# A change to a kernel

A Trainium2 kernel in raw Bass. Each change is traced through the code before it is run; then its result is given, and at the end why.

## The inputs

From the reference program:

~~~python
D_MODEL = 1024
BATCH = 1
SEQ = 512
DEPTH = 2
DEC_BATCH = 8
DEC_SEQ = 4
PAST_LEN = 256
PAGE_SIZE = 128
N_EVEN = (DEPTH + 1) // 2
N_ODD = DEPTH // 2
A_WIDTH = D_MODEL // 4
A_KERNEL = 3
DIL_GROUPS = ((128, 1), (512, 4), (2048, 16))
N_GROUPS_B = len(DIL_GROUPS)
HEADS_PER_GROUP = 4
HEAD_DIM = 64
B_QKV = N_GROUPS_B * HEADS_PER_GROUP * HEAD_DIM
B_OUT = HEADS_PER_GROUP * HEAD_DIM
IN_COLS = 3 * A_WIDTH + 3 * B_QKV
MIX_OUT = A_WIDTH + B_OUT
C_WIDTH = D_MODEL
C_KERNEL = 31
N_EXPERT_GROUPS = 4
EXPERTS_PER_GROUP = 8
N_EXPERTS = N_EXPERT_GROUPS * EXPERTS_PER_GROUP
TOP_K_IN_GROUP = 2
D_EXPERT = D_MODEL // 4
RMS_EPS = 1e-6
LN_EPS = 1e-5
NEG_INF = -1e30
kernel_name = "hybrid_shortconv_dilated_conformer_hmoe_step"
~~~

The reference program's inputs, by name, type and shape:

~~~text
x_prompt: float32 [1, 512, 1024]
x_sample: float32 [8, 4, 1024]
state_shortconv: float32 [1, 8, 2, 256]
cache_kv_w128: float32 [1, 8, 128, 2, 4, 64]
cache_kv_w512: float32 [1, 8, 256, 2, 4, 64]
cache_kv_w2048: float32 [1, 8, 256, 2, 4, 64]
state_conformer: float32 [1, 8, 30, 1024]
g_mix: float32 [2, 1024]
g_ffn: float32 [2, 1024]
g_final: float32 [1024]
w_in: float32 [1, 1024, 3072]
conv_a_w: float32 [1, 3, 256]
w_out: float32 [1, 512, 1024]
w_pw1: float32 [1, 1024, 2048]
b_pw1: float32 [1, 2048]
dw_w: float32 [1, 31, 1024]
dw_b: float32 [1, 1024]
ln_g: float32 [1, 1024]
ln_b: float32 [1, 1024]
w_pw2: float32 [1, 1024, 1024]
b_pw2: float32 [1, 1024]
w_router_group: float32 [2, 1024, 4]
b_router_group: float32 [2, 4]
w_router_expert: float32 [2, 1024, 32]
b_router_expert: float32 [2, 32]
w_gate: float32 [2, 32, 1024, 256]
w_up: float32 [2, 32, 1024, 256]
w_down: float32 [2, 32, 256, 1024]
~~~

## The kernel

This version passes the check below. Parts that the changes do not touch are left out, as marked.

~~~python
from contextlib import ExitStack
import concourse.bass as bass
import numpy as np
from concourse import mybir
F32 = mybir.dt.float32
BF16 = mybir.dt.bfloat16
I32 = mybir.dt.int32
ALU = mybir.AluOpType
ACT = mybir.ActivationFunctionType
AX = mybir.AxisListType
P = 128
D = 1024
KD = D // P
SEQ = 512
DEC_B, DEC_T = 8, 4
SAMPLES = DEC_B * DEC_T
TOK = SEQ + SAMPLES
TILES = 5
HALF = TOK // 2
ROWS = [P, P, P, P, SAMPLES]
# ... lines 21 to 24 left out
EXPERTS = 32
EGROUPS = 4
JOB = 64
ASSIGNED = 2 * TOK
MORE = (ASSIGNED - 1) // JOB
SLOT = 6144
SLOTS = 4
# ... lines 32 to 37 stand in the diff
KOFF = [0, 128, 384]
CACHED = 448
KV = 2 * CACHED + 4 * 256
C_ID, C_TRI, C_MEAN = 0, 128, 256
# ... lines 42 to 49 left out
V_BP1, V_DWB, V_LNG, V_LNB, V_CA, V_DW = 48, 64, 72, 80, 88, 94
V_RB = V_DW + KD * CK
V_RW = V_RB + 72
V_END = V_RW + 2 * KD * 64
# ... lines 54 to 58 left out
A_YT = A_U + 2 * 514 + 2 * 48
# ... lines 60 to 70 left out
B_U = KD * TOK
B_US = B_U + KD * UP
B_C = B_US + KD * DEC_B * US
B_SIG = B_C + KD * TOK
B_WIN = B_SIG + 2 * TOK
B_STD = B_WIN + SAMPLES * CK
B_ROW = B_STD + TOK
# ... lines 78 to 93 left out
def program(nc, x_in, w_mix0, kv_in, w_out, w_pw1, w_pw2, w_moe, smalls, consts, masks, rows, st_a, st_c,
            y_out, k_out, v_out, ua_p_out, ua_s_out, uc_p_out, uc_s_out):
    ctx = ExitStack()
    with ctx:
        def sb(name, shape, dt=F32):
            return ctx.enter_context(nc.sbuf_tensor(name, shape, dt))
        def sem(name):
            return ctx.enter_context(nc.semaphore(name))
        xn_dram = nc.dram_tensor("normed_rows", (TOK, D), F32, kind="Internal").ap()
        ys_dram = nc.dram_tensor("expert_outputs", ((EXPERTS + MORE) * JOB, D), F32, kind="Internal").ap()
        ring = sb("ring", [P, SLOTS, SLOT])
        X = sb("X", [P, TILES, D])
        cst = sb("cst", [P, C_END])
        sv = sb("sv", [P, V_END])
        ar = sb("ar", [P, ARENA])
# ... lines 109 to 119 left out
        def view(off, n, pat=None, parts=P, **dims):
            a = ar[0:parts, off:off + n]
            return a.rearrange(pat, **dims) if pat else a
# ... lines 123 to 131 left out
        dense_w = [sem(f"dense_w{c}") for c in range(4)]
        later_w = [sem(f"later_w{c}") for c in range(3)]
        wout_w = sem("wout_w")
        state_a_in = sem("state_a_in")
        state_c_in = sem("state_c_in")
        row_in = sem("row_in")
        zeros_made = sem("zeros_made")
        zeros_out = sem("zeros_out")
        outs_done = sem("outs_done")
# ... lines 141 to 146 left out
        xn_ready = sem("xn_ready")
        turned = sem("turned")
        hT_ready = sem("hT_ready")
# ... lines 150 to 172 left out
        o_done = sem("o_done")
        o_kept = sem("o_kept")
        wo_done = sem("wo_done")
        x_updated = sem("x_updated")
# ... lines 177 to 182 stand in the diff
        pe_conv_kept = sem("pe_conv_kept")
        sconv_made = sem("sconv_made")
        sconv_summed = sem("sconv_summed")
        sconv_kept = sem("sconv_kept")
# ... lines 187 to 193 left out
        pw2_done = sem("pw2_done")
        spread_kept = sem("spread_kept")
        y_ready = sem("y_ready")
        class Moe:
            def __init__(self):
# ... lines 199 to 217 left out
                self.w_in = [sem(f"w_in_{u}") for u in range(MSLOTS)]
# ... lines 219 to 223 left out
                self.down_done = sem("down_done")
                self.y_kept = sem("y_kept")
                self.y_out = [sem(f"y_out_{b}") for b in range(3)]
                self.gathered = [sem(f"gathered_{q}") for q in range(2 * TILES)]
                self.all_out = sem("all_out")
                self.combined = sem("combined")
        class Further:
            def __init__(self, n):
                self.ix = sem(f"ex_ix{n}")
                self.rows = sem(f"ex_rows{n}")
# ... lines 234 to 243 left out
        moe, ex = Moe(), [Further(0), Further(1)]
# ... lines 245 to 250 left out
        uS = view(A_U + 2 * 514, 96, "p (m b t) -> p m b t", m=2, b=DEC_B)
        yT = view(A_YT, 4 * TOK, "p (m t) -> p m t", m=4)
        qz = [view(A_QZ, 384, "p (g t) -> p g t", g=3),
              ring[:, 3, R_QZ:R_QZ + 384].rearrange("p (g t) -> p g t", g=3)]
        pT = [view(A_PT, 1280), ring[:, 3, R_PT:R_PT + 1280]]
        qbd = ring[:, 2, R_QBD:R_QBD + 1536].rearrange("p (g r b c) -> p g r b c", g=3, r=2, b=DEC_B)
        ps = ring[:, 2, R_PS:R_PS + 544]
        cu = view(B_U, KD * UP, "p (k t) -> p k t", k=KD)
        cs = view(B_US, KD * DEC_B * US, "p (k b t) -> p k b t", k=KD, b=DEC_B)
        cT = view(B_C, KD * TOK, "p (k t) -> p k t", k=KD)
        sigm = view(B_SIG, 2 * TOK, "p (h t) -> p h t", h=2)
        std = view(B_STD, TOK)
        brow = view(B_ROW, D)
        win = [view(o, SAMPLES * CK, "p (b i j) -> p b i j", b=DEC_B, i=DEC_T) for o in (B_WIN, B_ROW)]
        gfin = view(M_GF, D)
        xg = [view(M_G + D * v, D) for v in range(3)]
        xt = view(M_XT, D, "p (k t) -> p k t", k=KD)
        sg = view(M_SG, P)
        av = [view(M_ACT + P * b, P) for b in range(2)]
        aT = view(M_AT, P)
        yj = [view(M_Y + 512 * b, 512) for b in range(3)]
        yg = [ring[:, q // 2, 4096 + D * (q % 2):4096 + D * (q % 2) + D] for q in range(8)] + [xg[0], xg[1]]
        xe = view(M_EX, D, parts=JOB)
# ... lines 274 to 276 left out
        def slot(u):
            return ring[:, u, :] if u < SLOTS else view(M_W + SLOT * (u - SLOTS), SLOT)
        def loads_before(n, u):
            return n * len(range(u, EXPERTS, MSLOTS))
        def over_experts(eng, body):
            body(0, True, MSLOTS)
            with eng.Fori(1, EXPERTS // MSLOTS) as it:
# ... lines 284 to 302 left out
        def wait_conv(eng, k):
            eng.wait_ge(sconv_kept, k + 1)
            if k in PE_CONV:
                eng.wait_ge(pe_conv_kept, PE_CONV.index(k) + 1)
            else:
                eng.wait_ge(conv_done, k + 1 - sum(c < k for c in PE_CONV))
# ... lines 309 to 320 left out
        def _(sp):
            sp.dma_start(cst[:, :], consts).then_inc(consts_in, 16)
            sp.dma_start(sv[:, :], smalls).then_inc(smalls_in, 16)
            for i in range(3):
                sp.wait_ge(x_in_done[i], 16)
            sp.dma_start(ring[:, 0, :], w_mix0[0]).then_inc(dense_w[0], 16)
            sp.dma_start(view(A_YT, 6 * P), masks).then_inc(masks_in, 16)
            sp.dma_start(ring[:, 1, :], w_mix0[1]).then_inc(dense_w[1], 16)
            sp.dma_start(ring[:, 2, :], w_mix0[2]).then_inc(dense_w[2], 16)
            sp.wait_ge(zeros_out, 16 * 8)
            sp.dma_start(ring[:, 3, :], w_mix0[3]).then_inc(dense_w[3], 16)
            for c, m in enumerate((6, 12, 17)):
                n = KV * (3 if c < 2 else 2)
                sp.wait_ge(proj_done, m)
                sp.dma_start(ring[:, c, 0:n], kv_in[c, :, 0:n]).then_inc(later_w[c], 16)
# ... lines 336 to 348 stand in the diff
                        sp.wait_ge(pw2_done, TILES)
                    sp.dma_start(ring[:, u, :], w_moe[n, u]).then_inc(moe.w_in[u], 16)
                sp.wait_ge(moe.xn_out, 16 * TILES * (n + 1))
                sp.wait_ge(moe.routers, n + 1)
                for u in range(SLOTS, MSLOTS):
                    sp.dma_start(slot(u), w_moe[n, u]).then_inc(moe.w_in[u], 16)
                def weights(it, jobs):
                    for u in range(jobs):
                        sp.wait_ge(moe.down_done, MSLOTS * it + (EXPERTS * n + u + 1 - MSLOTS))
                        sp.sem_inc(moe.seen, 1)
                        b = (u - 2) % MSLOTS
                        sp.wait_ge(moe.w_in[b], 16 * it + 16 * (loads_before(n, b) + (u >= 2)))
                        sp.dma_start(slot(u), w_moe[n, bass.ds(MSLOTS * it + u, 1), :, :].rearrange(
                            "a p c -> (a p) c")).then_inc(moe.w_in[u], 16)
                with sp.Fori(1, EXPERTS // MSLOTS) as it:
# ... lines 364 to 377 stand in the diff
                sp.dma_start(y_out[P * i:P * i + ROWS[i], :], view(D * i, D, parts=ROWS[i])).then_inc(outs_done, 16)
            sp.wait_ge(outs_done, 16 * (TILES + 7))
        @block.gpsimd
        def _(pool):
            nc.gpsimd.memset(ring[:, 3, 0:D], 0.0).then_inc(zeros_made, 1)
            pool.wait_ge(zeros_made, 1)
            pool.wait_ge(dense_w[1], 16)
            for t in range(8):
                o = EXPERTS * JOB + P * t
                pool.dma_start(ys_dram[o:o + P, :], ring[:, 3, 0:D]).then_inc(zeros_out, 16)
# ... lines 388 to 391 left out
            nc.gpsimd.memset(ring[:, 2, R_QBD:R_QBD + 1536], 0.0).then_inc(pool_link, 1)
            pool.wait_ge(pool_link, 2)
            made = 0
            for g in range(GROUPS):
                for r in range(2):
                    for hh in range(2):
                        for bb in range(2):
                            src = qkT[64 * hh:64 * hh + 64, 2 * g + r, SEQ:TOK].rearrange(
# ... lines 400 to 403 left out
                            nc.gpsimd.tensor_copy(dst, src).then_inc(qbd_made, 1)
# ... lines 405 to 420 left out
            def experts(n):
# ... lines 422 to 432 left out
                def further_rows(it, u):
# ... lines 434 to 437 left out
                    with pool.If(chunks > 0):
                        before = count(1)
                        with pool.Fori(0, chunks) as c:
# ... lines 441 to 446 left out
                            pool.indirect_dma_start(xe, None, xn_dram, bass.IndirectOffsetOnAxis(ixe[0:JOB, 0:1], 0)
                                                    ).then_inc(ex[n].rows, 16)
# ... lines 449 to 461 left out
                pool.wait_ge(moe.all_out, n + 1)
                for q in range(2 * TILES):
                    i, k = q // 2, q % 2
                    pool.indirect_dma_start(
                        yg[q][0:ROWS[i], :], None, ys_dram,
                        bass.IndirectOffsetOnAxis(ix[0:ROWS[i], i, k:k + 1], 0)).then_inc(moe.gathered[q], 16)
# ... lines 468 to 474 stand in the diff
                    pool.wait_ge(sconv_summed, c - 1)
                rows_ = cs[:, c, :, :]
                windows = bass.AP(rows_.tensor, rows_.offset, [rows_.ap[0], [US, DEC_B], [1, DEC_T], [1, CK]])
                taps = sv[:, V_DW + CK * c:V_DW + CK * c + CK]
                nc.gpsimd.tensor_tensor(win[c % 2], windows, bcast(taps[:, None, None, :], [P, DEC_B, DEC_T, CK]), ALU.mult
# ... lines 480 to 482 left out
        def _(act):
            for i in range(TILES):
                act.dma_start(X[0:ROWS[i], i, :], x_in[P * i:P * i + ROWS[i], :]).then_inc(x_in_done[i], 16)
            links = [0]
            def link(ins):
                links[0] += 1
                ins.then_inc(act_link, 1)
                act.wait_ge(act_link, links[0])
            def norm(call):
                act.wait_ge(stats_set, 1)
                xn = xn_of(call)
                for s, i in tiles_of(call):
                    r = ROWS[i]
                    if call % 2 and s == 0:
                        act.wait_ge(pw2_done if call == 3 else wo_done, 1)
# ... lines 498 to 506 left out
                    nc.scalar.activation(stat[0:r, 1, i:i + 1], stat[0:r, 0, i:i + 1], ACT.Sqrt, scale=1.0 / D,
                                         bias=eps[0:r, 0:1]).then_inc(root_ready, 1)
                    if call < 4:
                        act.wait_ge(inv_ready, TILES * call + s + 1)
                        nc.scalar.activation(xn[0:r, i, :], X[0:r, i, :], ACT.Copy,
                                             scale=stat[0:r, 2, i:i + 1]).then_inc(xn_ready, 1)
                    if call % 2:
                        act.wait_ge(xn_ready, TILES * call + s + 1)
                        act.dma_start(xn_dram[P * i:P * i + r, :], xn[0:r, i, :]).then_inc(moe.xn_out, 16)
            norm(0)
            for m in range(23):
                b = 2 * (m % 3)
                if m == 20:
                    act.wait_ge(ss_max, 1)
                    nc.scalar.activation(ps, ps, ACT.Exp, bias=vec[:, 0:1], accum_out=vec[:, 1:2]).then_inc(ss_exp, 1)
# ... lines 522 to 538 left out
                nc.scalar.activation(dst.rearrange("p (h t) -> p h t", h=2), psum[:, b:b + 2, 0:HALF],
                                     ACT.Copy, scale=SCALE if m < 6 else 1.0).then_inc(proj_kept, 1)
                if m == 11:
                    act.wait_ge(proj_kept, 12)
                    act.dma_start(k_out, qkT[:, 6:12, :]).then_inc(outs_done, 16)
                if m == 17:
                    act.wait_ge(proj_kept, 17)
                    act.dma_start(v_out[0:SEQ, :].rearrange("(i p) c -> p i c", p=P), vS[:, 0:4, :]
                                  ).then_inc(outs_done, 16)
                    act.dma_start(v_out[SEQ:TOK, :], vS[0:SAMPLES, 4, :]).then_inc(outs_done, 16)
            act.wait_ge(u_made, 6)
            act.dma_start(ua_p_out, uP[:, :, SEQ:SEQ + 2]).then_inc(outs_done, 16)
            act.dma_start(ua_s_out, uS[:, :, :, 4:6]).then_inc(outs_done, 16)
# ... lines 552 to 586 left out
            def experts(n):
# ... lines 588 to 598 left out
                def silu(it, u, first):
                    act.wait_ge(moe.gu_done, MSLOTS * it + (EXPERTS * n + u + 1))
                    if not first or u:
                        act.wait_ge(moe.act_ready, MSLOTS * it + (EXPERTS * n + u))
                    nc.scalar.activation(sg, psum[:, u % 2, 0:P], ACT.Silu).then_inc(moe.sg_ready, 1)
                def store(job, y, done):
                    rows = ys_dram.rearrange("(j r) c -> j r c", r=JOB)[bass.ds(job, 1), :, :].rearrange(
                        "a r c -> (a r) c")
                    for q in range(2):
                        act.dma_start(rows[:, 512 * q:512 * q + 512], y[64 * q:64 * q + 64, :]).then_inc(done, 16)
                def keep_y(it, u, first):
                    b = u % 3
                    act.wait_ge(moe.down_done, MSLOTS * it + (EXPERTS * n + u + 1))
# ... lines 612 to 614 left out
                    act.wait_ge(moe.y_kept, MSLOTS * it + (EXPERTS * n + u + 1))
# ... lines 616 to 642 left out
                if n == 1:
                    act.dma_start(gfin, rows[1:2, :].to_broadcast([P, D])).then_inc(row_in, 16)
# ... lines 645 to 647 left out
                                               for o in (EXPERTS - 1, 2 * EXPERTS - 1))
                act.wait_ge(ex[n].out, 32 * (before_last + further_chunks) + 1)
                act.sem_inc(moe.all_out, 1)
            act.wait_ge(outs_done, 16 * 5)
            norm(1)
            experts(0)
            norm(2)
            act.dma_start(brow, rows[0:1, :].to_broadcast([P, D])).then_inc(row_in, 16)
            def keep_sconv(c):
                act.wait_ge(sconv_summed, c + 1)
                out = cT[:, c, SEQ:TOK]
                nc.scalar.activation(out, out, ACT.Identity, bias=sv[:, V_DWB + c:V_DWB + c + 1]
                                     ).then_inc(sconv_kept, 1)
            def keep_pe_conv(n):
                c = PE_CONV[n]
# ... lines 663 to 668 stand in the diff
                b = 2 * ((2 * c) % 3)
                act.wait_ge(z_done, 2 * c + 1)
                if c >= 2:
# ... lines 672 to 690 stand in the diff
                nc.scalar.activation(sq[:, k, :], cT[:, k, :], ACT.Square).then_inc(squared, 1)
            act.wait_ge(var_done, 1)
            nc.scalar.activation(std.rearrange("p (h t) -> p h t", h=2), psum[:, 4:6, 0:HALF], ACT.Sqrt,
                                 bias=eps[:, 1:2]).then_inc(std_ready, 1)
            for k in range(KD):
                act.wait_ge(scaled, k + 1)
                nc.scalar.activation(cT[:, k, :], cT[:, k, :], ACT.Silu, scale=sv[:, V_LNG + k:V_LNG + k + 1],
                                     bias=sv[:, V_LNB + k:V_LNB + k + 1]).then_inc(swish_done, 1)
            act.wait_ge(outs_done, 16 * 7)
# ... lines 700 to 703 left out
        def _(dve):
            links = [0]
            def link(ins):
                links[0] += 1
                ins.then_inc(dve_link, 1)
                dve.wait_ge(dve_link, links[0])
# ... lines 710 to 716 left out
            def norm(call, update):
# ... lines 718 to 722 left out
                for s in range(TILES + 1):
# ... lines 724 to 732 left out
                    if s:
                        t = order[s - 1]
                        r = ROWS[t]
                        for h in range(2):
                            dve.wait_ge(turned, 10 * call + 2 * (s - 1) + h + 1)
                            g = sv[:, V_GAIN + 8 * call + 4 * h:V_GAIN + 8 * call + 4 * h + 4]
                            nc.vector.tensor_tensor(
                                hT[:, 4 * h:4 * h + 4, P * t:P * t + r],
                                psum[:, turn_bank(call, s - 1, h), :].rearrange("p (k t) -> p k t", k=4)[:, :, 0:r],
                                bcast(g[:, :, None], [P, 4, r]), ALU.mult).then_inc(hT_ready, 1)
# ... lines 743 to 746 left out
            for g in (1, 2):
                src = view(A_YT + 2 * P * g, 2 * P)
                o = 3 * P + 4 * P * (g - 1)
                nc.vector.tensor_copy(mb[:, o:o + 3 * P].rearrange("p (j k) -> p j k", j=3),
                                      bcast(src[:, 0:P][:, None, :], [P, 3, P])).then_inc(masks_made, 1)
                nc.vector.tensor_copy(mb[:, o + 3 * P:o + 4 * P], src[:, P:2 * P]).then_inc(masks_made, 1)
            dve.wait_ge(masks_made, 6)
            for c in range(2):
# ... lines 755 to 760 left out
                nc.vector.tensor_tensor(uP[:, c, 2:2 + HALF], psum[:, b, 0:HALF], aIn[:, c, 0:HALF],
                                        ALU.mult).then_inc(u_made, 1)
                nc.vector.tensor_tensor(uP[:, c, 2 + HALF:2 + SEQ], psum[:, b + 1, 0:SEQ - HALF],
                                        aIn[:, c, HALF:SEQ], ALU.mult).then_inc(u_made, 1)
                nc.vector.tensor_tensor(
                    uS[:, c, :, 2:6], psum[:, b + 1, SEQ - HALF:HALF].rearrange("p (b t) -> p b t", b=DEC_B),
                    aIn[:, c, SEQ:TOK].rearrange("p (b t) -> p b t", b=DEC_B), ALU.mult).then_inc(u_made, 1)
# ... lines 768 to 771 left out
            nc.vector.tensor_reduce(vec[:, 0:1], ps, AX.X, ALU.max, negate=True).then_inc(ss_max, 1)
            dve.wait_ge(ss_exp, 1)
            link(nc.vector.reciprocal(vec[:, 2:3], vec[:, 1:2]))
            nc.vector.tensor_scalar(ps, ps, vec[:, 2:3], None, ALU.mult).then_inc(ss_norm, 1)
            dve.wait_ge(u_made, 6)
            dve.wait_ge(proj_kept, 21)
            for c in range(2):
# ... lines 779 to 788 left out
                nc.vector.tensor_tensor(yT[:, c, :], yT[:, c, :], gB[:, c, :], ALU.mult).then_inc(ya_made, 1)
            dve.wait_ge(so_turned, 1)
            for r in range(2):
                for hh in range(2):
                    for bb in range(2):
                        c = P * (2 * bb + r)
                        src = psum[64 * hh:64 * hh + 64, 0, c:c + P].rearrange("p (q c) -> p q c", q=4)
# ... lines 796 to 798 left out
                        nc.vector.tensor_copy(dst, src[:, :, o:o + 4]).then_inc(so_kept, 1)
            def maxima(n):
                dve.wait_ge(s_done, n + 1)
                nc.vector.tensor_reduce(vec[:, 4 + n % 2:5 + n % 2], scores_of(n), AX.X, ALU.max, negate=True
                                        ).then_inc(max_ready, 1)
            def normalise(n):
                sc = view(A_SC + 1280 * (n % 2), P * len(key_tiles(n)))
                dve.wait_ge(exp_done, n + 1)
                link(nc.vector.reciprocal(vec[:, 8 + n % 2:9 + n % 2], vec[:, 6 + n % 2:7 + n % 2]))
                nc.vector.tensor_scalar(sc, sc, vec[:, 8 + n % 2:9 + n % 2], None, ALU.mult).then_inc(p_ready, 1)
            maxima(0)
            for n in range(16):
                normalise(n)
                if n < 15:
                    maxima(n + 1)
            def add_from_psum(call, done):
# ... lines 815 to 820 stand in the diff
                                                ).then_inc(x_updated, 1)
                        return
                    dve.wait_ge(done, s + 1)
                    nc.vector.tensor_tensor(X[0:r, i, :], X[0:r, i, :],
                                            psum[0:r, b:b + 2, :].rearrange("p b c -> p (b c)"), ALU.add
                                            ).then_inc(x_updated, 1)
                return update
            def combine(n):
                def update(i):
                    r = ROWS[i]
                    for k in range(2):
                        q = 2 * i + k
                        dve.wait_ge(moe.gathered[q], 16 * (n + 1))
                        if k:
                            dve.wait_ge(moe.combined, TILES * n + i + 1)
                        nc.vector.scalar_tensor_tensor(out=X[0:r, i, :], in0=yg[q][0:r, :],
                                                       scalar=cw[0:r, i, k:k + 1], in1=X[0:r, i, :],
# ... lines 838 to 840 left out
            def experts(n):
# ... lines 842 to 961 left out
                def keep_rows(pair, first=False):
# ... lines 963 to 965 left out
                    for h in range(2):
                        g = sv[:, V_GPK + 8 * n + 4 * h:V_GPK + 8 * n + 4 * h + 4]
                        nc.vector.tensor_tensor(
                            xt[:, 4 * h:4 * h + 4, :],
                            psum[:, 3 + 4 * h, :].rearrange("p (k t) -> p k t", k=4),
                            bcast(g[:, :, None], [P, 4, P]), ALU.mult).then_inc(moe.rows_kept, 1)
                keep_rows(0, True)
                def gate_up(it, u, first):
                    dve.wait_ge(moe.sg_ready, MSLOTS * it + (EXPERTS * n + u + 1))
                    if not first or u >= 2:
                        dve.wait_ge(moe.at_done, MSLOTS * it + (EXPERTS * n + u - 1))
                    nc.vector.tensor_tensor(av[u % 2], sg, psum[:, u % 2, P:2 * P], ALU.mult
                                            ).then_inc(moe.act_ready, 1)
                def keep_at(it, u, first):
                    dve.wait_ge(moe.at_done, MSLOTS * it + (EXPERTS * n + u + 1))
                    if not first or u:
                        dve.wait_ge(moe.down_done, MSLOTS * it + (EXPERTS * n + u))
                    nc.vector.tensor_copy(aT, psum[:, 2, 0:P]).then_inc(moe.at_kept, 1)
                def further(it, u):
# ... lines 985 to 988 left out
                    with dve.If(chunks > 0):
                        before = count(1)
                        with dve.Fori(0, chunks) as c:
                            dve.wait_ge(ex[n].turned, before + c + 2)
                            nc.vector.tensor_tensor(
                                xeT, psum[:, 7, :].rearrange("p (k t) -> p k t", k=KD),
                                bcast(sv[:, V_GPK + 8 * n:V_GPK + 8 * n + 8][:, :, None], [P, KD, JOB]), ALU.mult
                                ).then_inc(ex[n].turns_kept, 1)
                            dve.wait_ge(ex[n].sg, before + c + 1)
                            nc.vector.tensor_tensor(ave, sge, psum[:, 6, P:2 * P], ALU.mult).then_inc(ex[n].act, 1)
                            dve.wait_ge(ex[n].at, before + c + 1)
                            nc.vector.tensor_copy(aTe, psum[:, 7, 0:P]).then_inc(ex[n].atk, 1)
                def body(it, first, jobs):
                    for u in range(jobs + 1):
                        if u < jobs:
                            gate_up(it, u, first)
                        if u % 2 and jobs == MSLOTS:
                            keep_rows(3 * it + (u // 2 + 1))
                        if u:
                            keep_at(it, u - 1, first)
                            further(it, u - 1)
                over_experts(dve, body)
            dve.wait_ge(outs_done, 16 * 5)
# ... lines 1012 to 1022 stand in the diff
                dve.wait_ge(z_done, 2 * c + 2)
                dve.wait_ge(sig_ready, c + 1)
                if c == 0:
                    dve.wait_ge(pool_link, 3)
                    dve.wait_ge(state_c_in, 16)
                s = sigm[:, c % 2, :]
                link(nc.vector.scalar_tensor_tensor(out=cu[:, c, CK - 1:CK - 1 + HALF], in0=psum[:, b, 0:HALF],
                                                    scalar=ba, in1=s[:, 0:HALF], op0=ALU.add, op1=ALU.mult))
                link(nc.vector.scalar_tensor_tensor(out=cu[:, c, CK - 1 + HALF:UP], in0=psum[:, b + 1, 0:SEQ - HALF],
                                                    scalar=ba, in1=s[:, HALF:SEQ], op0=ALU.add, op1=ALU.mult))
                nc.vector.scalar_tensor_tensor(
                    out=cs[:, c, :, CK - 1:US], in1=s[:, SEQ:TOK].rearrange("p (b t) -> p b t", b=DEC_B),
                    in0=psum[:, b + 1, SEQ - HALF:HALF].rearrange("p (b t) -> p b t", b=DEC_B),
                    scalar=ba, op0=ALU.add, op1=ALU.mult).then_inc(u_ready, 1)
# ... lines 1037 to 1050 stand in the diff
            def sample_sums(c):
                dve.wait_ge(sconv_made, c + 1)
                nc.vector.tensor_reduce(cT[:, c, SEQ:TOK].rearrange("p (b t) -> p b t", b=DEC_B), win[c % 2],
                                        AX.X, ALU.add).then_inc(sconv_summed, 1)
# ... lines 1055 to 1062 left out
            for k in range(KD):
                wait_conv(dve, k)
                nc.vector.tensor_tensor(cT[:, k, :].rearrange("p (h t) -> p h t", h=2),
                                        cT[:, k, :].rearrange("p (h t) -> p h t", h=2),
                                        psum[:, 2:4, 0:HALF], ALU.subtract).then_inc(centred, 1)
            dve.wait_ge(std_ready, 1)
            link(nc.vector.reciprocal(std, std))
            dve.wait_ge(centred, KD)
# ... lines 1071 to 1076 stand in the diff
            update = combine(1)
            update(0)
            for i in range(TILES):
                r = ROWS[i]
# ... lines 1081 to 1083 left out
                link(nc.vector.reciprocal(stat[0:r, 2, i:i + 1], stat[0:r, 1, i:i + 1]))
                nc.vector.scalar_tensor_tensor(out=view(D * i, D, parts=r), in0=X[0:r, i, :],
                                               scalar=stat[0:r, 2, i:i + 1], in1=gfin[0:r, :],
                                               op0=ALU.mult, op1=ALU.mult).then_inc(y_ready, 1)
        @block.tensor
        def _(pe):
            mm, tr = nc.tensor.matmul, nc.tensor.transpose
            pe.wait_ge(consts_in, 16)
            def turn(call, s):
                i = tiles_of(call)[s][1]
                r = ROWS[i]
                pe.wait_ge(xn_ready, TILES * call + s + 1)
                for h in range(2):
                    back = 1 if call % 2 else 2
                    if s >= back:
                        pe.wait_ge(hT_ready, 10 * call + 2 * (s - back) + h + 1)
# ... lines 1100 to 1109 left out
            pe.wait_ge(hT_ready, 10)
            hT = hT_of(0)
            def sample_scores():
                pe.wait_ge(proj_kept, 17)
                pe.wait_ge(qbd_made, 24)
                for c in range(3):
                    pe.wait_ge(later_w[c], 16)
# ... lines 1117 to 1132 left out
            for m in range(23):
# ... lines 1134 to 1137 left out
                if m in (0, 6, 12, 17):
                    pe.wait_ge(dense_w[chunk], 16)
# ... lines 1140 to 1238 left out
            def project(call, src, blocks, weights, done):
                for s, i in tiles_of(call):
                    r, b = ROWS[i], 2 * (s % 3)
                    if s >= 3:
                        pe.wait_ge(x_updated, TILES * (call - 1) + s - 2)
                    if s == 0:
                        for k in range(blocks):
                            if call == 3:
                                pe.wait_ge(swish_done, k + 1)
                            for q in range(4):
                                t = mm(psum[32 * q:32 * q + 32, b, 0:256], src[:, k, SEQ:TOK],
                                       weights(k, q // 2)[:, 256 * (q % 2):256 * (q % 2) + 256],
                                       start=k == 0, stop=k == blocks - 1, tile_position=(0, 32 * q))
                    for h in range(2 if s else 0):
                        for k in range(blocks):
                            t = mm(psum[0:r, b + h, :], src[:, k, P * i:P * i + r], weights(k, h),
                                   start=k == 0, stop=k == blocks - 1)
                    t.then_inc(done, 1)
                    if s:
                        turn(call, s - 1)
                turn(call, TILES - 1)
                pe.wait_ge(hT_ready, 10 * (call + 1))
# ... lines 1261 to 1265 left out
            def experts(n):
# ... lines 1267 to 1297 left out
                def turn_rows(it, v, first=False):
                    pe.wait_ge(moe.rows_in[v % 3], 16 * it + 16 * (n * len(range(v % 3, 16, 3)) + v // 3 + 1))
                    if not first:
                        pe.wait_ge(moe.rows_kept, MSLOTS * it + (2 * v + 32 * n))
# ... lines 1302 to 1306 left out
                def gate_up(it, u, first):
                    pe.wait_ge(moe.w_in[u], 16 * it + (16 * loads_before(n, u) + 16))
                    pe.wait_ge(moe.rows_kept, MSLOTS * it + (EXPERTS * n + 2 * (u // 2) + 2))
                    if not first or u >= 2:
                        pe.wait_ge(moe.act_ready, MSLOTS * it + (EXPERTS * n + u - 1))
# ... lines 1312 to 1318 left out
                def further(it, u, last):
# ... lines 1320 to 1324 left out
                    with pe.If(chunks > 0):
                        before = count(1)
                        with pe.Fori(0, chunks) as c:
                            pe.wait_ge(moe.rows_kept, MSLOTS * it + (EXPERTS * n + 2 * min(u // 2 + 2, last)))
                            pe.wait_ge(ex[n].rows, 16 * (before + c) + 16)
# ... lines 1330 to 1350 left out
                def turn_act(it, u, first):
                    pe.wait_ge(moe.act_ready, MSLOTS * it + (EXPERTS * n + u + 1))
                    if not first or u:
                        pe.wait_ge(moe.at_kept, MSLOTS * it + (EXPERTS * n + u))
                    tr(psum[:, 2, 0:P], av[u % 2], ident).then_inc(moe.at_done, 1)
                def down(it, u, first):
                    pe.wait_ge(moe.at_kept, MSLOTS * it + (EXPERTS * n + u + 1))
                    if not first or u >= 2:
                        pe.wait_ge(moe.y_kept, MSLOTS * it + (EXPERTS * n + u - 1))
# ... lines 1360 to 1364 left out
                    t.then_inc(moe.down_done, 1)
# ... lines 1366 to 1382 left out
            pe.wait_ge(hT_ready, 30)
            hT2 = hT_of(2)
            def conv(n):
                c = PE_CONV[n]
                pe.wait_ge(u_ready, c + 1)
                pe.wait_ge(diag_made, CK * (n + 1))
                for j in range(CK):
                    t = mm(psum[:, 6 + n, :], diag(n, j), cu[:, c, j:j + SEQ], start=j == 0, stop=j == CK - 1)
                t.then_inc(pe_conv_done, 1)
            for m in range(2 * KD):
                if m == 12:
                    conv(0)
                c, gate = m // 2, m % 2 == 0
# ... lines 1396 to 1408 stand in the diff
                        t = mm(psum[:, b + h, 0:HALF], w[:, k, o:o + P], hT2[:, k, HALF * h:HALF * h + HALF],
                               start=k == 0, stop=k == KD - 1)
                t.then_inc(z_done, 1)
            conv(1)
            pe.wait_ge(u_ready, KD)
            for k in range(KD):
                wait_conv(pe, k)
                for h in range(2):
                    t = mm(psum[:, 2 + h, 0:HALF], mean_of, cT[:, k, HALF * h:HALF * h + HALF], start=k == 0,
# ... lines 1418 to 1421 left out
                for h in range(2):
                    t = mm(psum[:, 4 + h, 0:HALF], mean_of, hT2[:, k, HALF * h:HALF * h + HALF], start=k == 0,
                           stop=k == KD - 1)
            t.then_inc(var_done, 1)
# ... lines 1426 to 1432 stand in the diff
    p = np.arange(P)
    c[:, C_ID:C_ID + P] = np.eye(P)
    c[:, C_TRI:C_TRI + P] = p[:, None] < p[None, :]
    c[:, C_MEAN:C_MEAN + P] = 1.0 / D
    neg = np.float32(NEG)
    b, i = p // 16, p % 4
    cols = np.arange(CACHED)
    ok = np.zeros((P, CACHED + 96), bool)
# ... lines 1441 to 1443 left out
    new = np.arange(32)
# ... lines 1445 to 1448 left out
    c[:, C_SM:C_SM + 544] = np.where(ok, 0, neg)
# ... lines 1450 to 1467 left out
    return np.concatenate([np.where(o, 0, NEG) for o in ok], 1).astype(np.float32)
# ... lines 1469 to 1471 left out
def kernel(**inputs):
# ... lines 1473 to 1475 left out
    cat, con = np.concatenate, np.ascontiguousarray
    arrays = {}
# ... lines 1478 to 1500 left out
    moe = np.empty((2, EXPERTS, P, SLOT), np.float32)
# ... lines 1502 to 1506 left out
    arrays["w_moe"] = moe
    def col(v):
        return v.reshape(-1, P).T
    def spread(v):
        return np.broadcast_to(v.reshape(1, -1), (P, v.size))
    router = [cat([a["w_router_group"][n], a["w_router_expert"][n], np.zeros((D, 28), np.float32)], 1)
              for n in range(2)]
    arrays["smalls"] = con(cat(
        [col(a["g_mix"][0]), col(a["g_ffn"][0]), col(a["g_mix"][1]), col(a["g_ffn"][1]),
         a["g_ffn"][0].reshape(P, KD), a["g_ffn"][1].reshape(P, KD), col(a["b_pw1"][0]), col(a["dw_b"][0]),
         col(a["ln_g"][0]), col(a["ln_b"][0]),
         a["conv_a_w"][0].reshape(3, 2, P).transpose(2, 1, 0).reshape(P, 6),
         a["dw_w"][0].reshape(CK, KD, P).transpose(2, 1, 0).reshape(P, KD * CK)]
        + [spread(cat([a["b_router_group"][n], a["b_router_expert"][n]])) for n in range(2)]
        + [blocks_of(r) for r in router], 1))
    arrays["consts"] = constants()
# ... lines 1523 to 1531 stand in the diff
    program(nc, *args)
    r = run_bass_kernel_spmd(nc, [arrays], core_ids=[0]).results[0]
    y, k, v, ua_p, ua_s, uc_p, uc_s = (np.asarray(r["out_" + n]) for n in outs)
    kv = np.stack([k.transpose(2, 1, 0).reshape(TOK, 3, 4, HD), v.reshape(TOK, 3, 4, HD)], 1)
    prompt, new = kv[0:SEQ], kv[SEQ:].reshape(DEC_B, DEC_T, 2, 3, 4, HD)
    p_kv = [con(prompt[SEQ - n:, :, g])[None, None] for g, n in enumerate((128, SEQ, SEQ))]
    s_kv = [con(new[:, :, :, g])[None] for g in range(3)]
    return (y[0:SEQ].reshape(1, SEQ, D), y[SEQ:].reshape(DEC_B, DEC_T, D),
# ... lines 1540 to 1543 stand in the diff
~~~

## The check

Each version is built for the chip and then run in the instruction-level simulator with its race detector on. The run must end, and the outputs must be finite and agree with the reference within bounds. A version can fail by a data race, a semaphore race, a deadlock, NaN or inf, wrong values, a read of memory that it has not written, or a refusal by the build. The simulator fills memory that was never written with NaN and refuses most reads of bytes that still belong to an earlier tile.

## Change 1, to the kernel above

~~~diff
--- before.py
+++ after.py
@@ -32,6 +32,8 @@
 MSLOTS = SLOTS + 2
 CK = 31
 PE_CONV = (1, 4)
+DVE_CONV = tuple(c for c in range(KD) if c not in PE_CONV)
+PW1_SLOT = (2, 3, 0, 1)
 UP = SEQ + CK - 1
 US = DEC_T + CK - 1
 KEYS = [128, 256, 64]
@@ -177,6 +179,7 @@
         z_done = sem("z_done")
         sig_ready = sem("sig_ready")
         u_ready = sem("u_ready")
+        tap0_made = sem("tap0_made")
         conv_done = sem("conv_done")
         diag_made = sem("diag_made")
         pe_conv_done = sem("pe_conv_done")
@@ -336,13 +339,13 @@
             sp.wait_ge(proj_done, 23)
             sp.dma_start(ring[:, 3, 0:4096], w_out).then_inc(wout_w, 16)
             def experts(n):
-                for u in (2, 0, 1, 3) if n == 0 else (2, 3, 0, 1):
+                for u in (2, 0, 1, 3) if n == 0 else (0, 1, 2, 3):
                     if n == 0:
                         if u < 3:
                             sp.wait_ge(so_done, 1)
                         else:
                             sp.wait_ge(wo_done, TILES)
-                    elif u >= 2:
+                    elif u < 2:
                         sp.wait_ge(z_done, 2 * KD)
                         sp.wait_ge(pe_conv_done, len(PE_CONV))
                     else:
@@ -364,14 +367,17 @@
                     weights(it, MSLOTS)
                 weights(EXPERTS // MSLOTS, EXPERTS % MSLOTS)
             experts(0)
-            sp.wait_ge(moe.all_out, 1)
             for c in range(4):
-                if c == 0:
-                    sp.wait_ge(moe.gathered[2 * TILES - 1], 16)
-                sp.dma_start(ring[:, c, 0:4096], w_pw1[c]).then_inc(dense_w[c], 16)
+                sp.wait_ge(moe.down_done, EXPERTS - MSLOTS + (PW1_SLOT[c] - EXPERTS) % MSLOTS + 1)
+                sp.dma_start(ring[:, PW1_SLOT[c], 0:4096], w_pw1[c]).then_inc(dense_w[c], 16)
+            sp.wait_ge(hT_ready, 30)
+            sp.dma_start(cs[:, :, :, :], st_c).then_inc(state_c_in, 16)
             for c in range(2):
                 sp.wait_ge(z_done, 4 * (c + 1))
-                sp.dma_start(ring[:, c, 0:4096], w_pw2[c]).then_inc(later_w[c], 16)
+                sp.dma_start(ring[:, PW1_SLOT[c], 0:4096], w_pw2[c]).then_inc(later_w[c], 16)
+            sp.wait_ge(u_ready, KD)
+            sp.dma_start(uc_p_out, cu[:, :, SEQ:UP]).then_inc(outs_done, 16)
+            sp.dma_start(uc_s_out, cs[:, :, :, :]).then_inc(outs_done, 16)
             experts(1)
             for i in range(TILES):
                 sp.wait_ge(y_ready, i + 1)
@@ -468,7 +474,6 @@
             experts(0)
             pool.wait_ge(hT_ready, 30)
             nc.gpsimd.memset(cu[:, :, 0:CK - 1], 0.0).then_inc(pool_link, 1)
-            pool.dma_start(cs[:, :, :, 0:CK - 1], st_c).then_inc(state_c_in, 16)
             for c in range(KD):
                 pool.wait_ge(u_ready, c + 1)
                 if c >= 2:
@@ -663,6 +668,11 @@
                 act.wait_ge(pe_conv_done, n + 1)
                 nc.scalar.activation(cT[:, c, 0:SEQ], psum[:, 6 + n, :], ACT.Identity,
                                      bias=sv[:, V_DWB + c:V_DWB + c + 1]).then_inc(pe_conv_kept, 1)
+            def first_tap(c):
+                act.wait_ge(u_ready, c + 1)
+                nc.scalar.activation(cT[:, c, 0:SEQ], cu[:, c, 0:SEQ], ACT.Identity,
+                                     scale=sv[:, V_DW + CK * c:V_DW + CK * c + 1],
+                                     bias=sv[:, V_DWB + c:V_DWB + c + 1]).then_inc(tap0_made, 1)
             for c in range(KD):
                 if c == 6:
                     keep_pe_conv(0)
@@ -672,19 +682,19 @@
                     act.wait_ge(u_ready, c - 1)
                 nc.scalar.activation(sigm[:, c % 2, :].rearrange("p (h t) -> p h t", h=2), psum[:, b:b + 2, 0:HALF],
                                      ACT.Sigmoid, bias=sv[:, V_BP1 + 8 + c:V_BP1 + 9 + c]).then_inc(sig_ready, 1)
+                if c == 0:
+                    first_tap(c)
                 if c < 2:
                     for j in range(CK):
                         o = V_DW + CK * PE_CONV[c] + j
                         nc.scalar.activation(diag(c, j), ident, ACT.Copy, scale=sv[:, o:o + 1]).then_inc(diag_made, 1)
                 else:
                     keep_sconv(c - 2)
+                if c in DVE_CONV[1:]:
+                    first_tap(c)
             keep_sconv(6)
             keep_pe_conv(1)
             keep_sconv(7)
-            act.wait_ge(u_ready, KD)
-            act.wait_ge(state_c_in, 16)
-            act.dma_start(uc_p_out, cu[:, :, SEQ:UP]).then_inc(outs_done, 16)
-            act.dma_start(uc_s_out, cs[:, :, :, DEC_T:US]).then_inc(outs_done, 16)
             sq = hT_of(2)
             for k in range(KD):
                 act.wait_ge(centred, k + 1)
@@ -815,6 +825,8 @@
                 def update(i):
                     s = (i + 1) % TILES
                     r, b = ROWS[i], 2 * (s % 3)
+                    if call == 3:
+                        link(nc.vector.tensor_tensor(X[0:r, i, :], X[0:r, i, :], brow[0:r, :], ALU.add))
                     if s == 0:
                         dve.wait_ge(spread_kept, call // 2 + 1)
                         nc.vector.tensor_tensor(X[0:r, i, :], X[0:r, i, :], xn_of(call)[0:r, i, :], ALU.add
@@ -1012,11 +1024,6 @@
             norm(1, add_from_psum(1, wo_done))
             experts(0)
             norm(2, combine(0))
-            dve.wait_ge(xn_ready, 3 * TILES)
-            dve.wait_ge(row_in, 16)
-            for i in range(TILES):
-                r = ROWS[i]
-                link(nc.vector.tensor_tensor(X[0:r, i, :], X[0:r, i, :], brow[0:r, :], ALU.add))
             def glu(c):
                 b = 2 * ((2 * c + 1) % 3)
                 ba = sv[:, V_BP1 + c:V_BP1 + c + 1]
@@ -1037,14 +1044,12 @@
             def conv(c):
                 dve.wait_ge(u_ready, c + 1)
                 out = cT[:, c, 0:SEQ]
-                for j in range(CK):
+                dve.wait_ge(tap0_made, DVE_CONV.index(c) + 1)
+                for j in range(1, CK):
                     w = sv[:, V_DW + CK * c + j:V_DW + CK * c + j + 1]
                     src = cu[:, c, j:j + SEQ]
-                    if j == 0:
-                        t = nc.vector.tensor_scalar(out, src, w, sv[:, V_DWB + c:V_DWB + c + 1], ALU.mult, ALU.add)
-                    else:
-                        t = nc.vector.scalar_tensor_tensor(out=out, in0=src, scalar=w, in1=out,
-                                                           op0=ALU.mult, op1=ALU.add)
+                    t = nc.vector.scalar_tensor_tensor(out=out, in0=src, scalar=w, in1=out,
+                                                       op0=ALU.mult, op1=ALU.add)
                     if j < CK - 1:
                         link(t)
                 t.then_inc(conv_done, 1)
@@ -1071,6 +1076,7 @@
             for k in range(KD):
                 nc.vector.tensor_tensor(cT[:, k, :], cT[:, k, :], std, ALU.mult).then_inc(scaled, 1)
             dve.wait_ge(outs_done, 16 * 7)
+            dve.wait_ge(row_in, 16)
             norm(3, add_from_psum(3, pw2_done))
             experts(1)
             dve.wait_ge(row_in, 32)
@@ -1396,13 +1402,14 @@
                 b = 2 * (m % 3)
                 if m % 4 == 0:
                     pe.wait_ge(dense_w[m // 4], 32)
+                slot1 = PW1_SLOT[m // 4]
                 if m >= 3:
                     p = m - 3
                     if p % 2 == 0:
                         pe.wait_ge(sig_ready, p // 2 + 1)
                     else:
                         pe.wait_ge(u_ready, p // 2 + 1)
-                w = ring[:, m // 4, 0:4096].rearrange("p (k c) -> p k c", k=KD)
+                w = ring[:, slot1, 0:4096].rearrange("p (k c) -> p k c", k=KD)
                 o = (256 if gate else 0) + P * (c % 2)
                 for h in range(2):
                     for k in range(KD):
@@ -1426,7 +1433,7 @@
             stay_warm(10, 6)
             for c in range(2):
                 pe.wait_ge(later_w[c], 32)
-            project(3, cT, KD, lambda k, h: ring[:, h, 512 * k:512 * k + 512], pw2_done)
+            project(3, cT, KD, lambda k, h: ring[:, PW1_SLOT[h], 512 * k:512 * k + 512], pw2_done)
             experts(1)
 def constants():
     c = np.zeros((P, C_END), np.float32)
@@ -1523,9 +1530,10 @@
     arrays["masks"] = prompt_masks()
     arrays["rows"] = np.stack([a["b_pw2"][0], a["g_final"]])
     arrays["st_a"] = con(a["state_shortconv"][0].reshape(DEC_B, 2, 2, P).transpose(3, 2, 0, 1))
-    arrays["st_c"] = con(a["state_conformer"][0].reshape(DEC_B, CK - 1, KD, P).transpose(3, 2, 0, 1))
+    arrays["st_c"] = np.pad(a["state_conformer"][0].reshape(DEC_B, CK - 1, KD, P).transpose(3, 2, 0, 1),
+                            ((0, 0), (0, 0), (0, 0), (0, DEC_T)))
     outs = {"y": (TOK, D), "k": (P, 6, TOK), "v": (TOK, 768), "ua_p": (P, 2, 2), "ua_s": (P, 2, DEC_B, 2),
-            "uc_p": (P, KD, CK - 1), "uc_s": (P, KD, DEC_B, CK - 1)}
+            "uc_p": (P, KD, CK - 1), "uc_s": (P, KD, DEC_B, US)}
     nc = bacc.Bacc("TRN2", target_bir_lowering=False, num_devices=1)
     args = [nc.dram_tensor(n, v.shape, F32, kind="ExternalInput").ap() for n, v in arrays.items()]
     args += [nc.dram_tensor("out_" + n, s, F32, kind="ExternalOutput").ap() for n, s in outs.items()]
@@ -1540,4 +1548,4 @@
             con(ua_p.transpose(2, 1, 0)).reshape(1, 1, 2, 256), *p_kv,
             con(uc_p.transpose(2, 1, 0)).reshape(1, 1, CK - 1, D),
             con(ua_s.transpose(2, 3, 1, 0)).reshape(1, DEC_B, 2, 256), *s_kv,
-            con(uc_s.transpose(2, 3, 1, 0)).reshape(1, DEC_B, CK - 1, D))
+            con(uc_s[..., DEC_T:].transpose(2, 3, 1, 0)).reshape(1, DEC_B, CK - 1, D))
~~~

### Trace

1. The hunks in order.
- Constants: DVE_CONV = (0, 2, 3, 5, 6, 7) and PW1_SLOT = (2, 3, 0, 1).
- New semaphore tap0_made.
- SP `experts(1)`: the order and waits of ring slots 0 to 3.
- SP between the experts: w_pw1 goes to slots 2, 3, 0, 1 on down_done; st_c is loaded by SP over all of cs; w_pw2 goes to slots 2, 3; uc_p_out and uc_s_out are issued by SP.
- Pool: the st_c DMA is removed.
- ACT: `first_tap` is added and the uc output DMAs are removed.
- DVE: the b_pw2 add over `brow` and its `row_in` wait leave the place before `glu`; the add enters `update` for call 3 and the wait moves before `norm(3)`.
- DVE `conv` starts at j = 1.
- PE: w_pw1 and w_pw2 are read through PW1_SLOT.
- Host: st_c is padded, uc_s is US wide and sliced on return.

2. Is w_pw1 loaded over expert weights still in use? The wait is `EXPERTS - MSLOTS + (PW1_SLOT[c] - EXPERTS) % MSLOTS + 1`, with MSLOTS = 6. Slot 2 gives 26 + 0 + 1 = 27, slot 3 gives 28, slot 0 gives 26 + 4 + 1 = 31, and slot 1 gives 32. Expert e sits in slot e % 6, so the last users are 26, 27, 30 and 31, whose down_done counts are 27, 28, 31 and 32. These agree. The overflow rows of `further` also read the weights. The running reload in `weights` frees a slot by the same down_done rule, but the place of `further` relative to `down` in PE's body is left out, so this stays unproved on the printed lines.

3. Do the early loads meet the gathered rows? `yg` for q < 8 lies in columns 4096 to 6143 of the ring slots, and w_pw1 fills 0 to 4095. The two are disjoint. PE reads after `dense_w[m // 4] >= 32` from `ring[:, slot1, 0:4096]`, so m = 0..3 uses slot 2, m = 4..7 slot 3, and m = 12..15 slot 1. The names match the loads.

4. w_pw2: c = 0 waits z_done 4 and writes slot 2, whose w_pw1 reader is m = 0..3. c = 1 waits 8 and writes slot 3, read by m = 4..7. `project(3, ...)` reads PW1_SLOT[h], slots 2 and 3, after later_w 32. In `experts(1)`, slots 0 and 1 wait z_done 16 and pe_conv_done 2, which ends w_pw1[2] and w_pw1[3]. Slots 2 and 3 wait pw2_done 5, after the last w_pw2 read. Where `diag` lies is left out; both waits fall after PE's two convolutions, since the Trainium skill's TensorE page has matmuls complete in program order.

5. State load. SP waits hT_ready 30, as Pool did, then fills cs, 34 columns per sample, with the last four zero from np.pad (30 + 4 = 34 = US). `glu(0)` waits state_c_in 16 before writing columns 30 to 33. Later glu calls follow on DVE, and Pool reads cs after u_ready. No write of the DMA is left to meet a glu write.

6. Output of the state. SP waits u_ready 8 and issues two DMAs, each adding 16 to outs_done. Five came earlier, so the waits for 16 * 7 in ACT and DVE can be met. uc_s is (P, KD, DEC_B, 34), and the host takes `[..., DEC_T:]`, 30 columns, the same 4 to 33 as before. SP reaches this before `experts(1)`, and no engine needs an expert load to produce u_ready 8. No cycle shows.

7. First tap. ACT for c = 0 issues the sigmoid (sig_ready 1), then waits u_ready 1. DVE's `glu(0)` needs sig_ready 1 only, so it proceeds. For c = 2, sigmoid 2 precedes keep_sconv(0), then first_tap(2) waits u_ready 3, which needs sig_ready 3, already issued. For c = 7 it waits u_ready 8. tap0_made counts 1 to 6, and DVE's `DVE_CONV.index(c) + 1` asks for 1, 2, ..., 6 for c = 0, 2, ..., 7. The DVE calling order (1055 to 1062) is left out, but a conv follows its own glu in any sane order, as conv waits u_ready. ACT's scale and bias are per-partition columns of sv, a form the ScalarE page allows. The arithmetic is tap 0 plus bias, as before.

8. Now the moved add. Who else uses `brow`'s bytes? `brow = view(B_ROW, D)` covers arena columns B_ROW to B_ROW + 1023. `win = [... for o in (B_WIN, B_ROW)]` with SAMPLES * CK = 32 * 31 = 992, so win[1] covers B_ROW to B_ROW + 991. They share 992 columns.

9. Formerly: ACT issues `act.dma_start(brow, ...).then_inc(row_in, 16)` after norm(2); DVE waits row_in 16, reads brow in five linked adds, and only then runs glu. Its u_ready released Pool, so win[1] was written after the row was both landed and consumed. That order rested wholly on the deleted lines `dve.wait_ge(row_in, 16)` and the loop of adds.

10. Afterwards: does anything order the brow DMA before Pool's win[1] write? Pool at c = 0 writes win[0] after u_ready 1. At c = 1 it waits u_ready 2 and writes win[1] with `nc.gpsimd.tensor_tensor(win[c % 2], ...)`. u_ready 2 comes from `glu(1)`, which waited z_done 4, sig_ready 2, pool_link 3 and state_c_in 16. None of these carries row_in. ACT does issue the brow DMA before sigmoid 0, but the issue is not the landing: the DMA page of the Trainium skill gives the completion semaphore as the only ordering. The first printed wait for row_in 16 is now after DVE's outs_done wait, past all eight sample convolutions. So the DMA's write and Pool's write of the same 992 columns are unordered, as is DVE's `sample_sums(1)` read of win[1].

11. What of the values? Even if the DMA lands early, win[1] is overwritten for c = 1, 3, 5 and 7. `update` in call 3 then adds `brow[0:r, :]`, whose first 992 columns hold products of window and tap for c = 7 rather than b_pw2. The result is wrong in X on every such schedule. If the DMA lands late instead, it spoils a window sum. No printed reload of brow exists.

12. Remaining places. Dropping `dve.wait_ge(xn_ready, 3 * TILES)` is harmless: the X add is now after pw2, and hT_ready 30 already implies xn_ready of norm(2). row_in 32 for gfin is asked for only after `experts(1)`, and gfin's DMA is issued in ACT's `experts(1)`, behind norm(3), so the two counts do not mix.

13. Weighing: the brow DMA against Pool's win[1] write is unordered on every schedule and is met at sample convolution c = 1, well before the corrupted bias reaches X in norm(3). With the race detector on, the forecast is a data race first. The wrong bias would be the next failure, seen if the detector let the early landing pass. The unproved `further` placement ranks far below.

Verdict before the run: it fails with a data race (chance of passing: 3 in 100).

### Result

The version failed with a data race.

~~~text
RaceCondition: Single-core race (core 0)
WRITE(ar) without proper synchronization with prior op WRITE(ar) that updates row_in to 16, but this WRITE only waited on row_in >= 0. The prior op is SDMA packets on HWDGE queue of Activation (qActDynamicHW) engines 0,1,2,3,4,5,6,7,8,9,10,11,12,13,14,15 (#79 on engine 0).
Prior Instruction I-3542 : ACT DMACopy out=[dt.float32@ar_set+17840:[[19968, 128], [1, 1024]]] in=[dt.float32@rows_set:[[0, 128], [1, 1024]]] queue=qActDynamicHW mode=Copy oob_is_err=True cce_op=AluOpType.bypass single_packet=False ant_dge_precooked=True  update:S[row_in]+=16
Current Instruction I-1274 :  PL TensorTensor wait:S[u_ready]>=2 out=[dt.float32@ar_set+17840:[[19968, 128], [1, 992]]] in=[dt.float32@ar_set+8960:[[19968, 128], [34, 8], [1, 4], [1, 31]], dt.float32@sv_set+125:[[1438, 128], [0, 8], [0, 4], [1, 31]]] op=AluOpType.mult  update:S[sconv_made]++1
~~~

## Trying a fix

Step 10 found this: Pool's product into `win[1]` (992 columns from 17840) waits only for u_ready 2, while ACT's `brow` DMA (1024 columns, row_in 16) may be in flight. Step 11 matters too: the row must arrive after the last use of `win[1]`.

~~~diff
--- before.py
+++ after.py
@@ -658,5 +658,4 @@
             experts(0)
             norm(2)
-            act.dma_start(brow, rows[0:1, :].to_broadcast([P, D])).then_inc(row_in, 16)
             def keep_sconv(c):
                 act.wait_ge(sconv_summed, c + 1)
@@ -696,4 +695,5 @@
             keep_pe_conv(1)
             keep_sconv(7)
+            act.dma_start(brow, rows[0:1, :].to_broadcast([P, D])).then_inc(row_in, 16)
             sq = hT_of(2)
             for k in range(KD):
~~~

`keep_sconv(7)` waits for sconv_summed 8, which follows Pool's last write and DVE's last read of `win[1]`. DVE still waits for row_in 16 before the adds, and the `gfin` DMA stays behind them, so no count changes. The risks are that a left-out view such as `xn_of(3)` overlaps `brow`, or that the first race hid another around the early w_pw1 loads or the first taps. Both seem less likely than a pass. Chance of passing: 83 in 100.

The patched version passed the check.

The pass bears out that the late load leaves neither the race nor a lost bias in the simulator; the patched version was not run on a chip. It cures the fault and keeps the moved adds. The row load can no longer overlap the eight sample convolutions. That the `gfin` DMA "stays behind them" rests on ACT's left-out `norm` lines. The early w_pw1 loads and the first taps were not tested alone.

## Why change 1 failed

A buffer's bytes may go to a second writer only after the first load has landed and any reads of it are over. In the kernel before the change, DVE's `dve.wait_ge(row_in, 16)` and the adds stood before `glu`, so Pool's u_ready wait inherited both.

A chip would be harmed (not run) unless the row landed only after the c = 7 sum: by the DMA page, issue is not landing and only the completion semaphore orders.

The trace in hindsight. The forecast was right. Steps 8 to 10 decided it, and the message names that very pair.

One statement in step 10 is false: "`glu(1)`, which waited z_done 4, sig_ready 2, pool_link 3 and state_c_in 16". The last two stand under `if c == 0`, so `glu(1)` waits z_done 4 and sig_ready 2; the others come through `glu(0)`. The conclusion stands, since neither carries row_in.

Step 7's "needs sig_ready 1 only" is also false: `glu(0)` waits z_done 2, pool_link 3 and state_c_in 16 as well. None of these needs ACT's first tap, so no deadlock follows.

Step 11's "If the DMA lands late instead, it spoils a window sum" is too wide: that takes a landing between a product in win[1] and its sum. A landing after the c = 7 sum spoils none.

Step 12's "the X add is now after pw2" is false: in `update` the `brow` add stands before `dve.wait_ge(spread_kept, ...)` and `dve.wait_ge(done, s + 1)`. Dropping the xn_ready wait is still harmless, by the step's other reason, hT_ready 30.

Step 7's "in any sane order" guesses at the left-out DVE calls. Step 12's "behind norm(3)" rests on left-out ACT lines. Step 2 left `further` open; the patched version keeps those loads and passes, which settles it only for the simulator and for the paths that the run took.

The second fault, step 11's overwritten bias, is gone from the patched version too. `brow` still shares 992 of its 1024 columns with win[1], but the row is loaded after their last use there.

To carry over. When a wait and its reads move later, list every buffer that shares the loaded bytes, and check whether the moved wait was all that ordered the DMA's landing and reading before another engine's writes there.
